# A change to a kernel

A Trainium2 kernel in Tile. Each change is traced through the code before it is run; then its result is given, and at the end why.

## The inputs

From the reference program:

~~~python
D_MODEL = 4096
BATCH = 1
SEQ = 256
DEPTH = 1
CHUNK = 64
N_LEFT_CHUNKS = 8
BAND = N_LEFT_CHUNKS + 1
A_WIDTH = D_MODEL // 2
A_HEAD_DIM = 128
A_HEADS = A_WIDTH // A_HEAD_DIM
REL_MAX = 128
REL_SIZE = REL_MAX + CHUNK
B_WIDTH = D_MODEL - A_WIDTH
POOL_WINDOWS = (2, 4, 8, 16)
B_GROUPS = len(POOL_WINDOWS)
B_GROUP_DIM = B_WIDTH // B_GROUPS
MIX_WIDTH = A_WIDTH + B_WIDTH
IN_COLS = 4 * A_WIDTH + 2 * B_WIDTH
XA_HEADS = 4
XA_HEAD_DIM = D_MODEL // 16
XA_WIDTH = XA_HEADS * XA_HEAD_DIM
N_MEM = 256
EPS = 1e-6
NEG_INF = -1e30
kernel_name = "hybrid_chunked_attn_multiscale_pool_block"
_drawn_inputs = setup_inputs
def setup_inputs(seed: int = 0) -> dict:
    key = jax.random.key(seed)
    ks = jax.random.split(key, 18)
    f32 = jnp.float32
    def nrm(k, shape, scale):
        return jax.random.normal(k, shape, f32) * scale
    def gain(k, shape):
        return 1.0 + 0.05 * jax.random.normal(k, shape, f32)
    return {
        "x": nrm(ks[0], (BATCH, SEQ, D_MODEL), 1.0),
        "mem": nrm(ks[1], (BATCH, N_MEM, D_MODEL), 1.0),
        "g_mix_pre": gain(ks[2], (DEPTH, D_MODEL)),
        "w_in": nrm(ks[3], (DEPTH, D_MODEL, IN_COLS), D_MODEL ** -0.5),
        "rel_bias": nrm(ks[4], (DEPTH, A_HEADS, REL_SIZE), 0.5),
        "w_pool": nrm(ks[5], (DEPTH, B_GROUPS, B_GROUP_DIM, B_GROUP_DIM), B_GROUP_DIM ** -0.5),
        "pool_scale": gain(ks[6], (DEPTH, B_WIDTH)),
        "w_out": nrm(ks[7], (DEPTH, MIX_WIDTH, D_MODEL), MIX_WIDTH ** -0.5),
        "g_mix_post": gain(ks[8], (DEPTH, D_MODEL)),
        "g_xa_pre": gain(ks[9], (DEPTH, D_MODEL)),
        "g_mem": gain(ks[10], (DEPTH, D_MODEL)),
        "w_xq": nrm(ks[11], (DEPTH, D_MODEL, XA_WIDTH), D_MODEL ** -0.5),
        "w_xk": nrm(ks[12], (DEPTH, D_MODEL, XA_WIDTH), D_MODEL ** -0.5),
        "w_xv": nrm(ks[13], (DEPTH, D_MODEL, XA_WIDTH), D_MODEL ** -0.5),
        "w_xo": nrm(ks[14], (DEPTH, XA_WIDTH, D_MODEL), XA_WIDTH ** -0.5),
        "g_xa_post": gain(ks[15], (DEPTH, D_MODEL)),
    }
def setup_inputs(seed=0):
    import zlib
    import numpy as np
    out = dict(_drawn_inputs(seed))
    spreads = {}
    factors = {}
    for name, (base, spread) in spreads.items():
        noise = np.random.default_rng([zlib.crc32(name.encode()), seed]).standard_normal(out[name].shape)
        drawn = base * np.exp(spread * noise) if base else spread * noise
        out[name] = __import__('jax').numpy.asarray(drawn.astype(out[name].dtype))
    for name, factor in factors.items():
        out[name] = (out[name] * factor).astype(out[name].dtype)
    return out
~~~

## The kernel

This version passes the check below.

~~~python
from contextlib import ExitStack
import numpy as np
import concourse.bass as bass
import concourse.tile as tile
from concourse import mybir
from concourse._compat import with_exitstack
from concourse.masks import make_identity
F32 = mybir.dt.float32
F32R = mybir.dt.float32r
AF = mybir.ActivationFunctionType
OP = mybir.AluOpType
AX = mybir.AxisListType
P = 128
S = 256
D = 4096
KT = D // P
NH = 16
HD = 128
XH = 4
XHD = 256
CHUNK = 64
REL_MAX = 128
EPS = 1e-6
SUB = 1024
WINDOWS = (2, 4, 8, 16)
NEG_INF = -1e30
G_MIX_PRE, G_MIX_POST, G_XA_PRE, G_MEM, G_XA_POST = 0, 32, 64, 96, 128
POOL_SCALE = 160
INV_COUNT = 176
NVEC = INV_COUNT + 4 * 16
XV_REST = 24
XO_HEAD = 6
XV_HEAD = 12
OUT_HEAD = 4
def stream_order():
    def cols(kind, c):
        return [[(kind, c, 8 * s + i) for i in range(8)] for s in range(KT // 8)]
    def strip(kind, g, k):
        return [(kind, g, k), (kind, g, k + 1)]
    subs = []
    for hg in range(4):
        subs += [strip("v", hg, k) for k in range(0, KT, 2)]
        for h in range(4 * hg, 4 * hg + 4):
            for c in (h, 16 + h, 48 + h):
                subs += cols("in", c)
    for g in range(4):
        for c in [64 + 4 * g + j for j in range(4)] + [80 + 4 * g + j for j in range(4)]:
            subs += cols("in", c)
        if g == 3:
            subs += [strip("xv", 0, k) for k in range(0, XV_HEAD, 2)]
        for c in (0, 2):
            subs += [[("pool", g, c + j, i) for j in range(2) for i in range(4)]]
    subs += [strip("xv", 0, k) for k in range(XV_HEAD, KT, 2)]
    for k in range(0, KT, 8):
        subs += [[("out", c, k + i) for i in range(8)] for c in range(OUT_HEAD)]
    for c in range(OUT_HEAD, KT):
        subs += cols("out", c)
    for k in range(0, KT, 2):
        subs += [[("xk", k)], [("xk", k + 1)]]
        if k < XV_REST:
            subs += [strip("xv", 1, k)]
    for c in range(8):
        subs += cols("xq", c)
    subs += [strip("xv", 1, k) for k in range(XV_REST, KT, 2)]
    for k in (0, 4):
        for c in range(0, XO_HEAD, 2):
            subs += [[("xo", c + j, k + i) for j in range(2) for i in range(4)]]
    for c in range(XO_HEAD, KT):
        subs += [[("xo", c, i) for i in range(8)]]
    return subs
@with_exitstack
def block_kernel(ctx: ExitStack, tc: tile.TileContext, x, mem, ws, relb, vecs, out):
    nc = tc.nc
    subs = stream_order()
    n = len(subs)
    LA = 3
    WB = LA + 1
    RAWB = 4
    XB = 3
    MB = 6
    const = ctx.enter_context(tc.tile_pool(name="const", bufs=1))
    big = ctx.enter_context(tc.tile_pool(name="big", bufs=1))
    wpool = ctx.enter_context(tc.tile_pool(name="wpool", bufs=1))
    xin = ctx.enter_context(tc.tile_pool(name="xin", bufs=XB))
    com = ctx.enter_context(tc.tile_pool(name="com", bufs=1))
    psum = ctx.enter_context(tc.tile_pool(name="psum", bufs=1, space=bass.MemoryType.PSUM))
    ctx.enter_context(tc.manual_schedule())
    free_banks = [f"b{j}" for j in range(8)]
    owner = {}
    def bank(name):
        tag = free_banks.pop(0)
        t = psum.tile([P, 512], F32, tag=tag, name=name)
        owner[id(t)] = (tag, t)
        return t
    def done(t):
        free_banks.append(owner.pop(id(t))[0])
    def buf(tag, shape, name, dtype=F32, bufs=1):
        return com.tile(shape, dtype, tag=tag, name=name, bufs=bufs)
    tasks, firsts = {}, {}
    def at(i, f, *a):
        tasks.setdefault(i, []).append((f, a))
    def first_at(i, f, *a):
        firsts.setdefault(i, []).append((f, a))
    def halves(name):
        t = [big.tile([P, 16, 512], F32R, tag=f"A{j}", name=f"{name}{j}") for j in range(2)]
        def part(kt, k=1):
            return t[kt // 16][:, kt % 16:kt % 16 + k, :]
        return part
    def pairs(ap):
        return ap.rearrange("p (a b) -> p a b", b=S)
    raws, Hs, Ls = {}, {}, {}
    def load_sub(s, cuts=1):
        if s < n:
            raws[s] = wpool.tile([P, SUB], F32, tag="raw", name="raw", bufs=RAWB)
            w = SUB // cuts
            for j in range(cuts):
                nc.sync.dma_start(raws[s][:, j * w:j * w + w], ws[s][:, j * w:j * w + w])
    def split_sub(s, cuts=1):
        if s >= n:
            return
        r = raws.pop(s)
        h = wpool.tile([P, SUB], F32R, tag="wh", name="wh", bufs=WB)
        l = wpool.tile([P, SUB], F32R, tag="wl", name="wl", bufs=WB)
        w = SUB // cuts
        for j in range(cuts):
            c = slice(j * w, j * w + w)
            nc.scalar.copy(h[:, c], r[:, c])
            nc.vector.tensor_sub(l[:, c], r[:, c], h[:, c].bitcast(F32))
        Hs[s], Ls[s] = h, l
    def load_x(src, c, store, tag, eng=None):
        store[c] = xin.tile([P, 2, S], F32, tag=tag, name=tag, bufs=XB)
        (eng or nc.sync).dma_start(store[c], src[c])
    def split_act(dst, src, g):
        nc.scalar.activation(dst[:, :S], src, AF.Copy, scale=g)
        nc.vector.scalar_tensor_tensor(dst[:, S:], src, g, dst[:, :S].bitcast(F32), op0=OP.mult, op1=OP.subtract)
    class Rms:
        def __init__(self, name):
            self.name = name
            self.acc = None
        def square(self, src):
            if self.acc is None:
                self.acc = buf("acc", [P, 2, S], f"acc_{self.name}")
                nc.scalar.activation(self.acc, src, AF.Square)
                self.sq = None
            else:
                self.sq = buf("sq", [P, 2, S], "sq", bufs=2)
                nc.scalar.activation(self.sq, src, AF.Square)
        def add(self):
            if self.sq is not None:
                nc.vector.tensor_add(self.acc, self.acc, self.sq)
                self.sq = None
        def sums(self, src=None, first=True, last=True):
            if first:
                self.p = bank("ms")
            src = self.acc if src is None else src
            for t in range(2):
                for j in range(2):
                    nc.tensor.matmul(self.p[:, t:t + 1], src[:, j, t * P:(t + 1) * P], ones[:, 0:1],
                                     start=first and t + j == 0, stop=last and j == 1, skip_group_check=True)
        def root(self):
            v = const.tile([P, 2], F32, name=f"v_{self.name}")
            nc.vector.tensor_scalar(v, self.p[:, 0:2], 1.0 / D, EPS, op0=OP.mult, op1=OP.add)
            done(self.p)
            self.r = const.tile([P, 2], F32, name=f"r_{self.name}")
            nc.gpsimd.tensor_tensor(out=self.r, in0=v, in1=half, op=OP.pow)
            self.dg = buf("dg", [P, 2, P], "dg")
            for t in range(2):
                nc.vector.tensor_scalar(self.dg[:, t, :], ident, self.r[:, t:t + 1], None, op0=OP.mult)
        def spread(self):
            self.q = bank("mr")
            nc.tensor.matmul(self.q[:, :S], ones, self.dg.rearrange("p a b -> p (a b)"), start=True, stop=True)
        def keep(self):
            self.R = buf("R", [P, S], f"R_{self.name}", bufs=2)
            nc.scalar.copy(self.R, self.q[:, :S])
            done(self.q)
        def all_at(self, i):
            at(i, self.sums)
            first_at(i + 1, self.root)
            at(i + 2, self.spread)
            first_at(i + 3, self.keep)
    def mm_cols(acc, H, L, kk, X, first, last):
        w = slice(kk * P, kk * P + P)
        nc.tensor.matmul(acc, H[:, w], X, start=first, stop=last, skip_group_check=True)
        nc.tensor.matmul(acc[:, :S], L[:, w], X[:, :S], start=False, stop=last, skip_group_check=True)
    def mm_strip(accs, H, L, kk, X, first, last):
        w = slice(kk * 512, kk * 512 + 512)
        for t in range(2):
            xh = X[:, t * P:(t + 1) * P]
            xl = X[:, S + t * P:S + (t + 1) * P]
            nc.tensor.matmul(accs[t], xh, H[:, w], start=first, stop=False)
            nc.tensor.matmul(accs[t], xl, H[:, w], start=False, stop=False)
            nc.tensor.matmul(accs[t], xh, L[:, w], start=False, stop=last)
    def mm_xk(accs, H, L, X, first, last):
        for j in range(8):
            o = accs[j // 2][:, (j % 2) * S:(j % 2) * S + S]
            w = slice(j * P, j * P + P)
            nc.tensor.matmul(o, H[:, w], X[:, :S], start=first and j % 2 == 0, stop=False, skip_group_check=True)
            nc.tensor.matmul(o, H[:, w], X[:, S:], start=False, stop=False, skip_group_check=True)
            nc.tensor.matmul(o, L[:, w], X[:, :S], start=False, stop=last, skip_group_check=True)
    def gather(acc, dst):
        t = buf("t1", [P, S], "t1", bufs=2)
        nc.scalar.copy(t, acc[:, S:])
        nc.vector.tensor_add(dst, acc[:, :S], t)
        done(acc)
    accs = {}
    where = {}
    for i, s in enumerate(subs):
        for t in s:
            where.setdefault(t[:-1], {})[t[-1]] = i
    def begin(*key):
        return min(where[key].values())
    def end(*key):
        return max(where[key].values())
    xch = {}
    rx = Rms("x")
    def x_prep(c):
        for j in range(2):
            kt = 2 * c + j
            split_act(xHL(kt)[:, 0, :], xch[c][:, j, :], gv[:, G_MIX_PRE + kt:G_MIX_PRE + kt + 1])
    def x_stat(c):
        rx.square(xch.pop(c))
        rx.add()
    rx.all_at(KT // 2 - LA + 2)
    hd = {}
    def head_v(hg):
        v = buf("v", [P, 2, 512], "v")
        a = accs.pop(("v", hg))
        for t in range(2):
            nc.scalar.activation(v[:, t, :], a[t], AF.Copy, scale=rx.r[:, t:t + 1])
            done(a[t])
        hd["v", hg] = v
    def scaled(key, dst, R):
        s = buf("t2", [P, S], "t2")
        gather(accs.pop(key), s)
        nc.vector.tensor_mul(dst, s, R.R)
    def head_qk(h, j):
        if j == 0:
            hd["qk", h] = buf("m0", [P, 2, S], "qk")
        scaled(("in", 16 * j + h), hd["qk", h][:, j, :], rx)
    def head_bias(h):
        hd["b", h] = buf("m1", [P, 512], "rb")[:, :384]
        nc.sync.dma_start(hd["b", h], relb[h])
    def head_scores(h):
        p = bank("sc")
        qk = hd.pop(("qk", h))
        nc.tensor.matmul(p[:, 0:P], qk[:, 0, 0:P], qk[:, 1, 0:P], start=True, stop=True)
        nc.tensor.matmul(p[:, P:384], qk[:, 0, P:S], qk[:, 1, :], start=True, stop=True)
        hd["s", h] = p
    parts = (slice(0, P), slice(P, 384))
    def head_max(h):
        e, p = buf("m2", [P, 512], "pr")[:, :384], hd.pop(("s", h))
        nc.vector.scalar_tensor_tensor(e, p[:, :384], HD ** -0.5, hd.pop(("b", h)), op0=OP.mult, op1=OP.add)
        done(p)
        st = buf("st", [P, 8], "st", bufs=2)
        for t, c in enumerate(parts):
            nc.vector.reduce_max(st[:, t:t + 1], e[:, c], axis=AX.X)
        nc.vector.tensor_scalar(st[:, 2:4], st[:, 0:2], -1.0, None, op0=OP.mult)
        hd["p", h] = e, st
    def head_exp(h):
        e, st = hd["p", h]
        for t, c in enumerate(parts):
            nc.scalar.activation(e[:, c], e[:, c], AF.Exp, bias=st[:, 2 + t:3 + t], accum_out=st[:, 4 + t:5 + t])
    def head_soft(h):
        e, st = hd.pop(("p", h))
        nc.vector.reciprocal(st[:, 6:8], st[:, 4:6])
        for t, c in enumerate(parts):
            nc.vector.tensor_scalar(e[:, c], e[:, c], st[:, 6 + t:7 + t], None, op0=OP.mult)
        hd["p", h] = e
    def head_turn(h):
        p, e = bank("pt"), hd.pop(("p", h))
        for j in range(3):
            nc.tensor.transpose(p[:, j * P:(j + 1) * P], e[:, j * P:(j + 1) * P], ident)
        hd["pt", h] = p
    def head_turned(h):
        t, p = buf("m3", [P, 512], "ptc")[:, :384], hd.pop(("pt", h))
        nc.scalar.copy(t, p[:, :384])
        done(p)
        hd["pt", h] = t
    def head_att(h):
        p, v, t = bank("at"), hd["v", h // 4], hd.pop(("pt", h))
        c = slice((h % 4) * P, (h % 4) * P + P)
        nc.tensor.matmul(p[:, :S], v[:, 0, c], t[:, 0:S], start=True, stop=False, skip_group_check=True)
        nc.tensor.matmul(p[:, P:S], v[:, 1, c], t[:, S:384], start=False, stop=True, skip_group_check=True)
        hd["at", h] = p
    ge = {}
    def silu_in(key):
        ge[key] = buf("ge", [P, 2, S], "ge")
        scaled(key, ge[key][:, 0, :], rx)
    def silu_exp(key):
        t = ge[key]
        nc.scalar.activation(t[:, 1, :], t[:, 0, :], AF.Exp, scale=-1.0)
    def silu(key, dst, scale=None):
        t = ge.pop(key)
        g, e = t[:, 0, :], t[:, 1, :]
        nc.vector.tensor_scalar(e, e, 1.0, None, op0=OP.add)
        nc.vector.reciprocal(e, e)
        if scale is None:
            nc.vector.tensor_mul(dst, g, e)
        else:
            nc.vector.scalar_tensor_tensor(dst, g, scale, e, op0=OP.mult, op1=OP.mult)
    def head_gate(h):
        hd["g", h] = buf("m5", [P, 512], "sg")[:, :S]
        silu(("in", 48 + h), hd["g", h])
    def head_y(h):
        p = hd.pop(("at", h))
        nc.vector.tensor_mul(yT["y"][:, h, :], p[:, :S], hd.pop(("g", h)))
        done(p)
    for hg in range(4):
        at(end("v", hg) + 1, head_v, hg)
    for h in range(NH):
        eq, ek, eg = (end("in", c) for c in (h, 16 + h, 48 + h))
        at(eq + 1, head_bias, h)
        at(eq + 1, head_qk, h, 0)
        at(ek + 1, head_qk, h, 1)
        at(ek + 3, head_scores, h)
        at(ek + 4, head_max, h)
        at(eg + 1, silu_in, ("in", 48 + h))
        at(ek + 6, head_exp, h)
        at(eg + 2, silu_exp, ("in", 48 + h))
        at(ek + 7, head_soft, h)
        at(eg + 4, head_gate, h)
        at(ek + 9, head_turn, h)
        at(ek + 10, head_turned, h)
        at(ek + 12, head_att, h)
        at(ek + 13, head_y, h)
    pg = {}
    def pool_u(g, c):
        if "uw" not in pg:
            pg["uw"] = buf("uw", [P, 8, S + 16], "uw")
            nc.vector.memset(pg["uw"][:, :, 0:16], 0.0)
        scaled(("in", 64 + 4 * g + c), pg["uw"][:, c, 16:], rx)
    def pool_sum(g, b, j):
        step, o = 1 << j, 4 + 2 * (1 - j % 2)
        src = pg["uw"][:, o:o + 2, :] if j else pg["uw"][:, 2 * b:2 * b + 2, :]
        o = 4 + 2 * (j % 2)
        nc.vector.tensor_add(pg["uw"][:, o:o + 2, 16:], src[:, :, 16:], src[:, :, 16 - step:S + 16 - step])
    def pool_d(g, b):
        if b == 0:
            pg["d", g] = buf("d", [P, 4, 512], "d", dtype=F32R)
        u = pg["uw"][:, 2 * b:2 * b + 2, :]
        o = 4 + 2 * (g % 2)
        w = pg["uw"][:, o:o + 2, :]
        f = buf("f", [P, 2, 16], "f")
        ic = gv[:, INV_COUNT + 16 * g:INV_COUNT + 16 * g + 16][:, None, :].to_broadcast([P, 2, 16])
        nc.vector.tensor_mul(f, w[:, :, 16:32], ic)
        d = w[:, :, 16:]
        nc.vector.scalar_tensor_tensor(d, d, 1.0 / WINDOWS[g], u[:, :, 16:], op0=OP.mult, op1=OP.subtract)
        nc.vector.tensor_sub(d[:, :, 0:16], f, u[:, :, 16:32])
    def pool_split(g, b):
        o = 4 + 2 * (g % 2)
        d = pg["uw"][:, o:o + 2, 16:]
        hl = pg["d", g][:, 2 * b:2 * b + 2, :]
        nc.scalar.copy(hl[:, :, :S], d)
        nc.vector.tensor_sub(hl[:, :, S:], d, hl[:, :, :S].bitcast(F32))
    def pool_gate(g, c):
        if c == 0:
            pg["g", g] = buf("v", [P, 4, S], "pg")
        k = POOL_SCALE + 4 * g + c
        silu(("in", 80 + 4 * g + c), pg["g", g][:, c, :], gv[:, k:k + 1])
    def pool_y(g, c):
        s = buf("t2", [P, S], "t2")
        gather(accs.pop(("pool", g, c)), s)
        nc.vector.tensor_mul(yT["y"][:, 16 + 4 * g + c, :], s, pg["g", g][:, c, :])
    for g in range(4):
        for c in range(4):
            at(end("in", 64 + 4 * g + c) + 1, pool_u, g, c)
            at(end("in", 80 + 4 * g + c) + 1, silu_in, ("in", 80 + 4 * g + c))
            at(end("in", 80 + 4 * g + c) + 2, silu_exp, ("in", 80 + 4 * g + c))
            at(end("in", 80 + 4 * g + c) + 3, pool_gate, g, c)
            at(end("pool", g, c) + 1, pool_y, g, c)
        for b in range(2):
            e = end("in", 64 + 4 * g + 3)
            slots = [e + k for k in ((2, 3, 4, 6, 8), (10, 11, 12, 14, 15))[b]]
            for j in range(g + 1):
                at(slots[j], pool_sum, g, b, j)
            at(slots[g + 1], pool_d, g, b)
            at(slots[g + 1] + 1, pool_split, g, b)
    mch, mHL = {}, {}
    rm = Rms("m")
    b = begin("in", 0) + 8
    for c in range(16):
        at(b + 6 * c, load_x, mem, c, mch, "min")
        at(b + 6 * c + 5, lambda c=c: rm.square(mch.pop(c)))
        at(b + 6 * c + 6, rm.add)
    rm.all_at(b + 6 * 15 + 8)
    count = [0]
    def m_prep(kt):
        mHL[kt] = buf(f"m{count[0] % MB}", [P, 512], "mhl", dtype=F32R)
        count[0] += 1
        split_act(mHL[kt], mch[kt // 2][:, kt % 2, :], gv[:, G_MEM + kt:G_MEM + kt + 1])
        if kt % 2:
            del mch[kt // 2]
    def m_pass(slots, lead, ahead):
        for kt, i in slots:
            if kt % 2 == 0:
                at(i - lead - ahead, load_x, mem, kt // 2, mch, "min")
            at(i - lead, m_prep, kt)
    m_pass(sorted(where["xv", 0].items()), 2, 3)
    m_pass(sorted(where["xk",].items()), 3, 3)
    m_pass([(k, i) for k, i in sorted(where["xv", 1].items()) if k >= XV_REST], 2, 2)
    kv = {}
    def xk_keep():
        kv["k"] = buf("uw", [P, 8, S], "k")
        for j, a in enumerate(accs.pop(("xk",))):
            nc.vector.tensor_mul(kv["k"][:, 2 * j:2 * j + 2, :], pairs(a), rm.R[:, None, :].to_broadcast([P, 2, S]))
            done(a)
    def xv_keep(s):
        if s == 0:
            kv["v"] = buf("d", [P, 8, S], "xv")
        for t, a in enumerate(accs.pop(("xv", s))):
            o = 4 * t + 2 * s
            nc.scalar.activation(kv["v"][:, o:o + 2, :], pairs(a), AF.Copy, scale=rm.r[:, t:t + 1])
            done(a)
    at(end("xk") + 1, xk_keep)
    for s in range(2):
        at(end("xv", s) + 1, xv_keep, s)
    yT = {}
    ry = Rms("y")
    def y_split(kt):
        if kt == 0:
            yT["hl"] = halves("yHL")
        dst, y = yT["hl"](kt, 2), yT["y"][:, kt:kt + 2, :]
        nc.scalar.copy(dst[:, :, :S], y)
        nc.vector.tensor_sub(dst[:, :, S:], y, dst[:, :, :S].bitcast(F32))
    for kt in range(0, KT, 2):
        at(begin("out", 0) - 5 + kt // 2, y_split, kt)
    def out_keep(c):
        if c == 0:
            yT["x2"] = big.tile([P, KT, S], F32, tag="Y", name="x2")
        gather(accs.pop(("out", c)), yT["x2"][:, c, :])
    def out_sq(c):
        ry.square(yT["x2"][:, c:c + 2, :])
    def out_add(c):
        ry.add()
        for k in (c, c + 1):
            nc.vector.tensor_scalar(yT["x2"][:, k, :], yT["x2"][:, k, :], gv[:, G_MIX_POST + k:G_MIX_POST + k + 1],
                                    None, op0=OP.mult)
    for c in range(KT):
        at(end("out", c) + 1, out_keep, c)
        if c % 2:
            at(end("out", c) + 2, out_sq, c - 1)
            at(end("out", c) + 3, out_add, c - 1)
    e_out = end("out", KT - 1)
    ry.all_at(e_out + 5)
    x2c, h2 = {}, {}
    r2 = Rms("2")
    def x2_sum(c):
        if c == 0:
            h2["hl"] = halves("h2HL")
        t = yT["x2"][:, 2 * c:2 * c + 2, :]
        nc.vector.tensor_mul(t, t, ry.R[:, None, :].to_broadcast([P, 2, S]))
        nc.vector.tensor_add(t, t, x2c.pop(c))
    def x2_split(c):
        r2.square(yT["x2"][:, 2 * c:2 * c + 2, :])
        for kt in (2 * c, 2 * c + 1):
            split_act(h2["hl"](kt)[:, 0, :], yT["x2"][:, kt, :], gv[:, G_XA_PRE + kt:G_XA_PRE + kt + 1])
        r2.add()
    b = e_out + 8
    room = begin("xq", 0) - b
    for c in range(KT // 2):
        i = b + (c * room) // (KT // 2)
        at(i - 4, load_x, x, c, x2c, "xin")
        at(i, x2_sum, c)
        at(i + 1, x2_split, c)
    r2.all_at(begin("xq", 0) + 1)
    xa = {}
    def xq_keep(c):
        if c == 0:
            xa["qe"] = buf("v", [P, 2, 512], "qe")
        scaled(("xq", c), xa["qe"][:, 0, (c % 2) * S:(c % 2) * S + S], r2)
    sc = XHD ** -0.5
    def xa_scores(h):
        p, q, k = bank("xs"), pairs(xa["qe"][:, 0, :]), kv["k"]
        for i in range(2):
            for j in range(2):
                nc.tensor.matmul(p[:, i * S:(i + 1) * S], q[:, j, i * P:(i + 1) * P], k[:, 2 * h + j, :],
                                 start=j == 0, stop=j == 1)
        xa["s", h] = p
    def xa_max(h):
        xa["st"] = buf("st", [P, 8], "xst", bufs=2)
        nc.vector.reduce_max(xa["st"][:, 0:2], pairs(xa["s", h]), axis=AX.X)
        nc.vector.tensor_scalar(xa["st"][:, 2:4], xa["st"][:, 0:2], -sc, None, op0=OP.mult)
    def xa_exp(h):
        p, e, st = xa.pop(("s", h)), pairs(xa["qe"][:, 1, :]), xa["st"]
        for i in range(2):
            nc.scalar.activation(e[:, i, :], p[:, i * S:(i + 1) * S], AF.Exp, bias=st[:, 2 + i:3 + i], scale=sc,
                                 accum_out=st[:, 4 + i:5 + i])
        done(p)
        xa["e", h] = e, st
    def xa_soft(h):
        e, st = xa.pop(("e", h))
        nc.vector.reciprocal(st[:, 6:8], st[:, 4:6])
        for i in range(2):
            nc.vector.tensor_scalar(e[:, i, :], e[:, i, :], st[:, 6 + i:7 + i], None, op0=OP.mult)
        xa["p", h] = e
    def xa_turn(h):
        p, e = bank("xt"), xa.pop(("p", h))
        for j in range(2):
            for i in range(2):
                nc.tensor.transpose(p[:, j * S + i * P:j * S + (i + 1) * P], e[:, i, j * P:(j + 1) * P], ident)
        xa["pt", h] = p
    def xa_turned(h):
        t, p = buf(("ge", "xt")[h % 2], [P, 2, S], "xtc"), xa.pop(("pt", h))
        nc.scalar.copy(t, pairs(p))
        done(p)
        xa["pt", h] = t
    def xa_att(h):
        p, t = bank("xat"), xa.pop(("pt", h))
        for d in range(2):
            for j in range(2):
                v = kv["v"][:, 4 * j + h, d * P:(d + 1) * P]
                nc.tensor.matmul(p[:, d * S:(d + 1) * S], v, t[:, j, :], start=j == 0, stop=j == 1)
        xa["at", h] = p
    def xa_out(h):
        if h == 0:
            xa["o"] = big.tile([P, 8, 512], F32R, tag="A1", name="xoHL")
        a = xa.pop(("at", h))
        p, o = pairs(a), xa["o"][:, 2 * h:2 * h + 2, :]
        nc.scalar.copy(o[:, :, :S], p)
        nc.vector.tensor_sub(o[:, :, S:], p, o[:, :, :S].bitcast(F32))
        done(a)
    for c in range(8):
        at(end("xq", c) + (1 if c else 2), xq_keep, c)
    e = end("xq", 7)
    for h in range(XH):
        i = end("xq", 2 * h + 1)
        at(i + 2, xa_scores, h)
        first_at(i + 3, xa_max, h)
        at(i + 3, xa_exp, h)
        first_at(i + 4, xa_soft, h)
    for h in (0, 1):
        i = end("xq", 2 * h + 1)
        at(i + 5, xa_turn, h)
        first_at(i + 6, xa_turned, h)
        at(e + 1, xa_att, h)
        first_at(e + 2, xa_out, h)
    at(e + 1, xa_turn, 2)
    first_at(e + 2, xa_turned, 2)
    at(e + 5, xa_turn, 3)
    first_at(e + 6, xa_turned, 3)
    e = end("xv", 1)
    for h in (2, 3):
        at(e + 2, xa_att, h)
        first_at(e + 3, xa_out, h)
    rz = Rms("z")
    def xo_keep(c):
        if c == 0:
            yT["y2"] = big.tile([P, KT, S], F32, tag="A0", name="y2")
        gather(accs.pop(("xo", c)), yT["y2"][:, c, :])
    def xo_sq(c):
        rz.square(yT["y2"][:, c:c + 2, :])
    def xo_add(c):
        if c < KT - 2:
            rz.add()
        for k in (c, c + 1):
            nc.vector.tensor_scalar(yT["y2"][:, k, :], yT["y2"][:, k, :], gv[:, G_XA_POST + k:G_XA_POST + k + 1],
                                    None, op0=OP.mult)
    for c in range(KT):
        e = end("xo", c) + 1
        at(e, xo_keep, c)
        if c % 2 and c < KT - 1:
            at(e + 1, xo_sq, c - 1)
            first_at(e + 2, xo_add, c - 1)
    def finish():
        xo_sq(KT - 2)
        rz.sums(rz.sq, first=False)
        rz.root()
        rz.spread()
        xo_add(KT - 2)
        R = rz.q[:, :S][:, None, :]
        y, z = yT["y2"], yT["x2"]
        def scale(a, b):
            nc.vector.tensor_mul(y[:, a:b, :], y[:, a:b, :], R.to_broadcast([P, b - a, S]))
        def add(eng, a, b):
            eng.tensor_add(y[:, a:b, :], y[:, a:b, :], z[:, a:b, :])
            (nc.scalar if eng is nc.gpsimd else nc.sync).dma_start(out[:, a:b, :], y[:, a:b, :])
        v, g = nc.vector, nc.gpsimd
        plan = ((scale, 0, 2), (add, v, 0, 2), (scale, 2, 4), (scale, 4, 8), (add, g, 4, 8), (add, v, 2, 4),
                (scale, 8, 12), (scale, 12, 16), (add, g, 12, 16), (add, v, 8, 12), (scale, 16, 20),
                (scale, 20, 24), (add, g, 20, 24), (add, v, 16, 20), (scale, 24, 28), (add, g, 24, 26),
                (scale, 28, 32), (add, v, 26, 28), (add, v, 28, 30), (add, v, 30, 32))
        for f, *a in plan:
            f(*a)
        done(rz.q)
    at(n - 1, lambda: rz.sums(last=False))
    at(n, finish)
    def mm(i):
        H, L = Hs.pop(i), Ls.pop(i)
        for kk, t in enumerate(subs[i]):
            kind, key, kt = t[0], t[:-1], t[-1]
            first, last = kt == 0, kt == {"pool": 3, "xo": 7}.get(kind, KT - 1)
            if kind == "xk":
                if first:
                    accs[key] = [bank("xk") for _ in range(4)]
                mm_xk(accs[key], H, L, mHL[kt], first, last)
                continue
            strip = kind in ("v", "xv")
            if first:
                accs[key] = [bank("va"), bank("vb")] if strip else bank("acc")
            if kind == "xv":
                X = mHL[kt]
            elif kind in ("v", "in"):
                X = xHL(kt)[:, 0, :]
            elif kind == "pool":
                X = pg["d", key[1]][:, kt, :]
            elif kind == "out":
                X = yT["hl"](kt)[:, 0, :]
            elif kind == "xq":
                X = h2["hl"](kt)[:, 0, :]
            else:
                X = xa["o"][:, kt, :]
            (mm_strip if strip else mm_cols)(accs[key], H, L, kk, X, first, last)
    gv = const.tile([P, NVEC], F32, name="gv")
    nc.sync.dma_start(gv, vecs)
    load_x(x, 0, xch, "xin", nc.scalar)
    load_sub(0, 2)
    for s in range(1, RAWB):
        if s < XB:
            load_x(x, s, xch, "xin")
        load_sub(s)
    ident = const.tile([P, P], F32, name="ident")
    make_identity(nc, ident)
    ones = const.tile([P, P], F32, name="ones")
    nc.vector.memset(ones, 1.0)
    half = const.tile([P, 2], F32, name="half")
    nc.vector.memset(half, -0.5)
    nc.scalar.activation(const.tile([P, 2], F32, name="warm"), half, AF.Exp)
    xHL = halves("xHL")
    yT["y"] = big.tile([P, KT, S], F32, tag="Y", name="y")
    for i in range(-LA, n + 1):
        s = i + LA
        for f, a in firsts.pop(i, []):
            f(*a)
        if s < KT // 2:
            x_prep(s)
        split_sub(s, 1 if s else 2)
        if s < KT // 2:
            x_stat(s)
            if s + XB < KT // 2:
                load_x(x, s + XB, xch, "xin")
        load_sub(s + RAWB)
        for f, a in tasks.pop(i, []):
            f(*a)
        if 0 <= i < n:
            mm(i)
    assert not tasks and not firsts, (sorted(tasks), sorted(firsts))
def weight_stream(w):
    def cols(a):
        return np.ascontiguousarray(a.reshape(a.shape[0] // P, P, -1))
    w_in, w_out, w_xo = cols(w["w_in"][0]), cols(w["w_out"][0]), cols(w["w_xo"][0])
    w_xq, w_xk, w_xv = cols(w["w_xq"][0]), cols(w["w_xk"][0]), cols(w["w_xv"][0])
    pool = [cols(w["w_pool"][0, g]) for g in range(4)]
    subs = stream_order()
    ws = np.empty((len(subs), P, SUB), np.float32)
    tiles = {"in": w_in, "out": w_out, "xq": w_xq, "xo": w_xo}
    for i, s in enumerate(subs):
        o = 0
        for t in s:
            kt = t[-1]
            if t[0] == "v":
                a = w_in[kt][:, 4096 + 512 * t[1]:4096 + 512 * t[1] + 512]
            elif t[0] == "xv":
                a = w_xv[kt][:, 512 * t[1]:512 * t[1] + 512]
            elif t[0] == "xk":
                a = w_xk[kt]
            elif t[0] == "pool":
                a = pool[t[1]][kt][:, P * t[2]:P * t[2] + P]
            else:
                a = tiles[t[0]][kt][:, P * t[1]:P * t[1] + P]
            ws[i, :, o:o + a.shape[1]] = a
            o += a.shape[1]
        assert o == SUB
    return ws
def bias_tiles(rel_bias):
    def tile_of(q0, nk):
        q, k = q0 + np.arange(P)[:, None], np.arange(nk)[None, :]
        b = rel_bias[0][:, np.clip(q - k, -(CHUNK - 1), REL_MAX) + CHUNK - 1]
        return np.where((k // CHUNK <= q // CHUNK)[None], b, np.float32(NEG_INF))
    return np.ascontiguousarray(np.concatenate([tile_of(0, P), tile_of(P, S)], axis=2).astype(np.float32))
def kernel(**inputs):
    import concourse.bacc as bacc
    from concourse.bass_utils import run_bass_kernel_spmd
    w = {k: np.asarray(v) for k, v in inputs.items()}
    def tokens(a):
        t = a[0].T.reshape(KT // 2, 2, P, S)
        return np.ascontiguousarray(t.transpose(0, 2, 1, 3))
    vecs = np.empty((P, NVEC), np.float32)
    for o, name in ((G_MIX_PRE, "g_mix_pre"), (G_MIX_POST, "g_mix_post"), (G_XA_PRE, "g_xa_pre"), (G_MEM, "g_mem"),
                    (G_XA_POST, "g_xa_post"), (POOL_SCALE, "pool_scale")):
        v = w[name][0].reshape(-1, P).T
        vecs[:, o:o + v.shape[1]] = v
    for g, win in enumerate(WINDOWS):
        vecs[:, INV_COUNT + 16 * g:INV_COUNT + 16 * g + 16] = 1.0 / np.minimum(np.arange(16) + 1, win)
    arrays = {
        "x_dram": tokens(w["x"]),
        "mem_dram": tokens(w["mem"]),
        "ws_dram": weight_stream(w),
        "relb_dram": bias_tiles(w["rel_bias"]),
        "vecs_dram": vecs,
    }
    nc = bacc.Bacc("TRN2", target_bir_lowering=False, num_devices=1)
    args = [nc.dram_tensor(k, a.shape, mybir.dt.from_np(a.dtype), kind="ExternalInput").ap() for k, a in arrays.items()]
    args.append(nc.dram_tensor("out_dram", (P, KT, S), F32, kind="ExternalOutput").ap())
    with tile.TileContext(nc) as tc:
        block_kernel(tc, *args)
    r = run_bass_kernel_spmd(nc, [arrays], core_ids=[0])
    o = r.results[0]["out_dram"]
    return np.ascontiguousarray(o.transpose(2, 1, 0).reshape(1, S, D))
~~~

## The check

Each version is built for the chip and then run in the instruction-level simulator with its race detector on. The run must end, and the outputs must be finite and agree with the reference within bounds. A version can fail by a data race, a semaphore race, a deadlock, NaN or inf, wrong values, a read of memory that it has not written, or a refusal by the build. The simulator fills memory that was never written with NaN and refuses most reads of bytes that still belong to an earlier tile. Tile gives a tile its slot at its first write; tiles of one tag take their slots in the order in which the code first writes them, while other ready work may be reordered; a deadlock over slots is found when the kernel is built. The race detector takes semaphore waits and drains, with what follows from them, as order. Queue order serves between TensorE's matmuls and transposes, except in the row-tile case below; on another engine it does not order a compute instruction's write after an earlier compute instruction's read, whatever the distance. It also counts as data races, when nothing orders them, two engines on one PSUM bank and 32-partition quadrant, reads included; two matmuls from different row tiles of one tiling mode into one bank and quadrant; and two Pool instructions in which different Q7 cores both read or both write the same 16 partitions, the cores being counted from each operand's start partition. A wait on an engine's compute instruction covers its earlier compute instructions. Most reads of SBUF or PSUM bytes last written under another tensor's name are refused, padding included.

## Change 1, to the kernel above

~~~diff
--- before.py
+++ after.py
@@ -30,28 +30,32 @@
 NVEC = INV_COUNT + 4 * 16
 XV_REST = 24
 XO_HEAD = 6
-XV_HEAD = 12
 OUT_HEAD = 4
 def stream_order():
     def cols(kind, c):
         return [[(kind, c, 8 * s + i) for i in range(8)] for s in range(KT // 8)]
     def strip(kind, g, k):
         return [(kind, g, k), (kind, g, k + 1)]
+    def pool(g):
+        return [[("pool", g, c + j, i) for j in range(2) for i in range(4)] for c in (0, 2)]
     subs = []
     for hg in range(4):
         subs += [strip("v", hg, k) for k in range(0, KT, 2)]
         for h in range(4 * hg, 4 * hg + 4):
             for c in (h, 16 + h, 48 + h):
                 subs += cols("in", c)
+    xv = [strip("xv", 0, k) for k in range(0, KT, 2)]
     for g in range(4):
-        for c in [64 + 4 * g + j for j in range(4)] + [80 + 4 * g + j for j in range(4)]:
+        for j, c in enumerate([64 + 4 * g + j for j in range(4)] + [80 + 4 * g + j for j in range(4)]):
             subs += cols("in", c)
-        if g == 3:
-            subs += [strip("xv", 0, k) for k in range(0, XV_HEAD, 2)]
-        for c in (0, 2):
-            subs += [[("pool", g, c + j, i) for j in range(2) for i in range(4)]]
-    subs += [strip("xv", 0, k) for k in range(XV_HEAD, KT, 2)]
+            if j % 2 if g else j == 7:
+                subs.append(xv.pop(0))
+        if g < 3:
+            subs += pool(g)
+    subs += xv
     for k in range(0, KT, 8):
+        if k == 16:
+            subs += pool(3)
         subs += [[("out", c, k + i) for i in range(8)] for c in range(OUT_HEAD)]
     for c in range(OUT_HEAD, KT):
         subs += cols("out", c)
@@ -377,43 +381,42 @@
             at(slots[g + 1] + 1, pool_split, g, b)
     mch, mHL = {}, {}
     rm = Rms("m")
-    b = begin("in", 0) + 8
-    for c in range(16):
-        at(b + 6 * c, load_x, mem, c, mch, "min")
-        at(b + 6 * c + 5, lambda c=c: rm.square(mch.pop(c)))
-        at(b + 6 * c + 6, rm.add)
-    rm.all_at(b + 6 * 15 + 8)
     count = [0]
-    def m_prep(kt):
+    def m_prep(kt, stat):
         mHL[kt] = buf(f"m{count[0] % MB}", [P, 512], "mhl", dtype=F32R)
         count[0] += 1
         split_act(mHL[kt], mch[kt // 2][:, kt % 2, :], gv[:, G_MEM + kt:G_MEM + kt + 1])
         if kt % 2:
-            del mch[kt // 2]
-    def m_pass(slots, lead, ahead):
+            c = mch.pop(kt // 2)
+            if stat:
+                rm.square(c)
+    def m_pass(slots, lead, ahead, stat=False):
         for kt, i in slots:
             if kt % 2 == 0:
                 at(i - lead - ahead, load_x, mem, kt // 2, mch, "min")
-            at(i - lead, m_prep, kt)
-    m_pass(sorted(where["xv", 0].items()), 2, 3)
+            at(i - lead, m_prep, kt, stat)
+            if stat and kt % 2:
+                at(i - lead + 1, rm.add)
+    m_pass(sorted(where["xv", 0].items()), 2, 3, True)
+    rm.all_at(end("xv", 0) + 1)
     m_pass(sorted(where["xk",].items()), 3, 3)
     m_pass([(k, i) for k, i in sorted(where["xv", 1].items()) if k >= XV_REST], 2, 2)
     kv = {}
     def xk_keep():
-        kv["k"] = buf("uw", [P, 8, S], "k")
+        kv["k"] = buf("d", [P, 8, S], "k")
         for j, a in enumerate(accs.pop(("xk",))):
             nc.vector.tensor_mul(kv["k"][:, 2 * j:2 * j + 2, :], pairs(a), rm.R[:, None, :].to_broadcast([P, 2, S]))
             done(a)
     def xv_keep(s):
         if s == 0:
-            kv["v"] = buf("d", [P, 8, S], "xv")
+            kv["v"] = buf("uw", [P, 8, S], "xv")
         for t, a in enumerate(accs.pop(("xv", s))):
             o = 4 * t + 2 * s
             nc.scalar.activation(kv["v"][:, o:o + 2, :], pairs(a), AF.Copy, scale=rm.r[:, t:t + 1])
             done(a)
     at(end("xk") + 1, xk_keep)
     for s in range(2):
-        at(end("xv", s) + 1, xv_keep, s)
+        at(end("xv", s) + (1 if s else 2), xv_keep, s)
     yT = {}
     ry = Rms("y")
     def y_split(kt):
@@ -422,8 +425,8 @@
         dst, y = yT["hl"](kt, 2), yT["y"][:, kt:kt + 2, :]
         nc.scalar.copy(dst[:, :, :S], y)
         nc.vector.tensor_sub(dst[:, :, S:], y, dst[:, :, :S].bitcast(F32))
-    for kt in range(0, KT, 2):
-        at(begin("out", 0) - 5 + kt // 2, y_split, kt)
+    for c in range(KT // 2):
+        at(begin("out", 0) + (min(c - 3, -1) if c < 4 else c - 4 if c < 14 else c - 3), y_split, 2 * c)
     def out_keep(c):
         if c == 0:
             yT["x2"] = big.tile([P, KT, S], F32, tag="Y", name="x2")
~~~

### Trace

1. Hunks in order.
   - `stream_order`: `XV_HEAD` goes. The sixteen xv-0 strips are spread over the pool columns, and `pool(3)` moves between out k=8 and k=16.
   - mem statistics: the separate load and square loop goes. `m_prep` now squares through `rm`, touching tags "min", "sq", "acc" and m0..m5, and `rm.all_at` moves to `end("xv", 0) + 1`.
   - `kv["k"]` goes from tag "uw" to "d", and `kv["v"]` from "d" to "uw". `xv_keep(0)` runs one tick later.
   - `y_split` gets a new schedule, touching tags A0, A1 and "Y".

2. Stream. The test `if j % 2 if g else j == 7` reads as `(j % 2) if g else (j == 7)`. Group 0 pops one strip; groups 1 to 3 pop four each, at j=1,3,5,7. That is 13, and `subs += xv` adds 3, so 16 in all. `pop(0)` keeps kt ascending, so `first = kt == 0` and `last` at 31 hold. The pool total is still 8 subs. `weight_stream` calls the same function, so the data follows. No other line names `XV_HEAD`.

3. Call the last xv-0 sub E. Then E-2..E are the leftovers, E-3 is the strip popped at j=7, and the last sub of column 95 is E-4. `begin("out", 0)` is E+1; call that tick 0. Out k=0 covers ticks 0..3, k=8 covers 4..7, pool(3) covers 8 and 9, k=16 covers 10..13, and k=24 covers 14..17.

4. Is `yHL` complete before each out matmul? Tasks of a tick precede its `mm`.
   - c=0,1,2,3 run at -3,-2,-1,-1, so kt 0..7 are ready at tick 0.
   - c=4..7 run at 0..3, for the subs at 4..7.
   - c=8..11 run at 4..7, for 10..13.
   - c=12,13 run at 8 and 9; c=14,15 run at `c - 3` = 11 and 12, for 14..17.

   Every consumer follows its producer.

5. Is y itself written by then? kt 28..31 come from `pool_y(3, c)` at `end("pool", 3, c) + 1`: tick 9 for c=0,1 and tick 10 for c=2,3. The splits of 28,29 and 30,31 run at 11 and 12. kt 24..27 come from group 2, long before. `x2` takes tag "Y" in `out_keep(0)`, at `end("out", 0) + 1` = 14+1 = 15, after the last y read at 12.

6. Tags A0/A1: `halves("yHL")` is first written at tick -3, which is E-2. The last `xHL` reader is `mm(E-4)`. That emission is earlier, so the slot wait points backwards and forms no cycle.

7. "min" has three slots. For sub i the load is at i-5 and both preps at i-2. In the consecutive run E-3..E, tick T has preps of sub T+2 appended in an earlier loop trip than the load of sub T+5. Live loads at T are T+2, T+3 and T+4; the prep pops T+2, squares it, and then the load takes its slot. `rm.square(c)` is emitted inside `m_prep` on the odd kt, before that load. The tile is therefore read before its successor is written.

8. m0..m5: two tiles per sub, so sub i reuses the slots of sub i-3. Prep of i at tick i-2 follows `mm(i-3)`. Do heads still hold these tags? Head 15's last use is `ek + 13`, and with eg = ek+4 that is eg+9. The first xv sub is eg+33 (eight columns of four), its preps at eg+31. Closed.

9. `rm` order: `at(i - lead, m_prep...)` gives the square at i-2, and `rm.add` runs at i-1. On consecutive subs, tick i-1 holds the add of sub i, appended first, and then the preps of sub i+1, so `self.sq` is consumed before it is replaced. The first square makes `acc` with `sq` None, and `add` skips. The final add is at E-1; `sums` runs at E+1, `root` at the start of E+2, `spread` at E+3, `keep` at the start of E+4. All sixteen chunks are counted once: kt odd gives 16 squares. "acc" was released by `rx` far earlier, and `ry` first squares after `end("out", 1)`, tick 15.

10. Does `xv_keep(0)` read `rm.r` unwritten? It runs in `tasks` at E+2, while `root` runs in `firsts` at E+2, which the loop calls first. The added `+ 2` is exactly needed. `xk_keep` reads `rm.R` far after E+4. Tag "R" has two slots: `rm.R` sits beside `rx.R`, whose last reader is `silu_in` of column 95 at E-3; `ry.R` replaces `rx.R`. `r2.R` is written only after xk.

11. "uw": does group 3's pool work end before `kv["v"]`? Let e be the end of column 79. Last `pool_split(3, 1)` is at 15+1 = e+16. A strip at e+1, sixteen gate subs with strips after j=5 and j=7, and three leftovers put E at e+22, so `xv_keep(0)` is at e+24. Groups 1 and 2: the last split is at most e+15, against pool matmuls from e+20. Group 0: split at e+12, matmuls from e+18, since its only strip follows j=7.

12. "d": `pg["d", 3]` is read by `mm` at ticks 8 and 9; `kv["k"]` is written after xk ends. [P,4,512] and [P,8,256] fp32 are the same 8 KiB, and "uw" remains sized by [P,8,272], so no space grows. `kv["v"]` blocks `4*t + 2*s` cover 0,1,4,5 for s=0 and 2,3,6,7 for s=1. `xa_att` of heads 0 and 1 reads 4j+h, that is 0,1,4,5; heads 2 and 3 read after s=1. Only own-name bytes are read.

13. "v": `pg["g", 3]` is now read until tick 10. The next tile on that tag is `qe`, at xq. Group 3's gate writes finish at E-4+3 = E-1, before pool(3).

14. PSUM: va and vb are held from group 0 to E+2. Beside them are one column accumulator, or two in a pool sub. At E+1: va, vb, "ms" and one out, four banks. At E+3: three outs and "mr". At ticks 8 and 9: four outs plus two pool banks; `pool_y` at 9 frees two before `mm` takes two. Eight never run out. The Trainium skill's PSUM page says a start matmul clears bits across its whole bank in the quadrants it writes; each long group owns its bank, so interleaving does not disturb the strips.

15. Operands: the square is a ScalarE ACTIVATE from SBUF to SBUF, as an SBUF chunk of [P,2,S]; `xv_keep` evacuates PSUM on ScalarE with a [P,1] scale, legal. Semaphores are generated, and no hand-written wait went with the removed loop. mem is now read once for both uses, and `mch` keys are popped before xk reloads them.

16. Weighing: nothing found fails. The riskiest new access is `y_split` of kt 30,31, fed by the delayed pool; `c - 3` puts it at tick 12, two after `pool_y`. Next is `xv_keep(0)` on `rm.r`, closed by the `firsts` loop. The forecast is that the check passes.

Verdict before the run: it passes the check (chance of passing: 93 in 100).

### Result

The version passed the check.

## Why change 1 passed

A near version deadlocked:

~~~text
DeadlockException: Deadlock detected!
Tile xv_10379 (needed by I-10380, InstActivation from kernel.py::415) is waiting for a slot of tag 'd' of pool 'com' (bufs=1); all of that tag's slots are held by d_9920.
Tile raw_10405 (needed by I-10406, InstDMACopy from kernel.py::121) is waiting for a slot of tag 'raw' (without tag= or offset=, a tile's tag is its name) of pool 'wpool' (bufs=4); all of that tag's slots are held by raw_10294, raw_10318, raw_10340, raw_10377.
If the tiles on a line above must be live at the same time, raise bufs= for their tag or give some of them another tag.
  line 707, in kernel: with tile.TileContext(nc) as tc:
~~~

From that version to this one:

~~~diff
--- before.py
+++ after.py
@@ -404,5 +404,5 @@
     kv = {}
     def xk_keep():
-        kv["k"] = buf("uw", [P, 8, S], "k")
+        kv["k"] = buf("d", [P, 8, S], "k")
         for j, a in enumerate(accs.pop(("xk",))):
             nc.vector.tensor_mul(kv["k"][:, 2 * j:2 * j + 2, :], pairs(a), rm.R[:, None, :].to_broadcast([P, 2, S]))
@@ -410,5 +410,5 @@
     def xv_keep(s):
         if s == 0:
-            kv["v"] = buf("d", [P, 8, S], "xv")
+            kv["v"] = buf("uw", [P, 8, S], "xv")
         for t, a in enumerate(accs.pop(("xv", s))):
             o = 4 * t + 2 * s
~~~

The easiest break was the storage for `kv["v"]`. Moving `pool(3)` between out k=8 and k=16 keeps `pg["d", 3]` live until its matmuls at E+9 and E+10, where E is the last xv-0 sub, while `xv_keep(0)` runs at E+2. The line that holds is `kv["v"] = buf("uw", [P, 8, S], "xv")`: "uw" has its last group-3 read at e+16 (e the end of column 79), and `xv_keep(0)` comes at e+24. `kv["k"]` takes "d" only after xk, when `pool(3)` is long done.

The near version kept `kv["v"]` on "d". Its message names it: `xv_10379` waits for tag 'd', held by `d_9920`. The rest is likely, since the message prints no full cycle: the ScalarE activation of `xv_keep` stands before the `nc.scalar.copy` of the `pool(3)` weights, split at E+6 and E+7. Without those, the matmuls that would free `d_9920` never come; the four held `raw` tiles fit copies stuck behind it.

The deciding rule, one slot per tag with `bufs=1` released after its last access, comes from the code and the message. In the original kernel the same "d" line was protected by order: `pool(3)` came ten strips before the end of xv-0.

The trace in hindsight. The deciding steps are 11 and 12: "uw" is last read at e+16 against `xv_keep(0)` at e+24, and "d" is read at ticks 8 and 9 (E+9 and E+10) before `kv["k"]` is written. Step 12 gives the fact that breaks the near version, but does not say that the old "d" placement would now deadlock; step 16 ranks `y_split` and `rm.r` as the riskiest accesses instead. Recounted and right: 13 plus 3 strips, E = e+22, splits of kt 30,31 at tick 12 after `pool_y` at 10. The slot and bank counts are settled when the kernel is built; the rest of the pass is the simulator's, and no chip run is shown.

To carry over. When a change delays a block of matmuls past another result's evacuation, check each `bufs=1` tag the delayed block still reads. A new tile on that tag, written by an engine that must also prepare the block's operands, can close a slot cycle.
